# A change to a kernel

A Trainium2 kernel in raw Bass. Each change is traced through the code before it is run; then its result is given, and at the end why.

## The inputs

From the reference program:

~~~python
D_MODEL = 1024
BATCH = 1
SEQ = 256
DEPTH = 2
NSA_HEADS = 8
NSA_GROUPS = 2
NSA_HPG = NSA_HEADS // NSA_GROUPS
NSA_DK = 64
NSA_DV = 64
CMP_BLOCK = 32
CMP_STRIDE = 16
SLC_BLOCK = 64
N_SELECT = 16
WINDOW = 512
MLA_HEADS = 8
MLA_NOPE = 64
MLA_ROPE = 32
MLA_V = 64
MLA_Q_RANK = 384
MLA_KV_RANK = 256
ROPE_THETA = 10000.0
D_FF = 2816
N_MOD = 9
Q_BLOCK = 128
NORM_EPS = 1e-6
IN_SPLITS = (
    NSA_HEADS * NSA_DK,
    NSA_GROUPS * NSA_DK,
    NSA_GROUPS * NSA_DV,
    NSA_GROUPS * NSA_DK,
    NSA_GROUPS * NSA_DV,
    NSA_GROUPS * NSA_DK,
    NSA_GROUPS * NSA_DV,
    3 * NSA_HEADS,
    MLA_Q_RANK,
    MLA_KV_RANK,
    MLA_ROPE,
    2 * D_MODEL,
)
IN_TOTAL = sum(IN_SPLITS)
N_MIXERS = 2
N_A_LAYERS = (DEPTH + 1) // 2
N_B_LAYERS = DEPTH // 2
RMS_EPS = 1e-6
LRU_WIDTH = D_MODEL
LRU_HEADS = 4
LRU_BLOCK = LRU_WIDTH // LRU_HEADS
CONV_WIDTH = 4
LRU_C = 8.0
RWKV_HEAD = 64
RWKV_HEADS = D_MODEL // RWKV_HEAD
DECAY_LORA = 64
AAA_LORA = 64
GATE_LORA = 128
def setup_inputs(seed=0):
    out = dict(first_inputs(seed))
    for name, value in second_inputs(seed + 1).items():
        if name != "x":
            out[name + "_2"] = value
    return out
def setup_inputs(seed=0):
    import zlib
    import numpy as np
    out = dict(_drawn_inputs(seed))
    spreads = {}
    factors = {'cmpk_pe': 3.374,
     'mla_q_norm': 8.0,
     'mla_kv_norm': 5.332,
     'a_conv_b_2': 2.81,
     'a_gate_b_2': 8.0,
     'b_w1_2': 8.0,
     'b_w2_2': 8.0,
     'b_a0_2': 2.907,
     'b_a1_2': 2.999,
     'b_a2_2': 3.08,
     'b_gn_b_2': 33.685,
     'a_b_in_2': 3.126,
     'b_gn_g_2': 2.667}
    for name, (base, spread) in spreads.items():
        noise = np.random.default_rng([zlib.crc32(name.encode()), seed]).standard_normal(out[name].shape)
        drawn = base * np.exp(spread * noise) if base else spread * noise
        out[name] = __import__('jax').numpy.asarray(drawn.astype(out[name].dtype))
    for name, factor in factors.items():
        out[name] = (out[name] * factor).astype(out[name].dtype)
    return out
~~~

## The kernel

This version passes the check below. Parts that the changes do not touch are left out, as marked.

~~~python
import numpy as np
import concourse.bass as bass
from concourse import mybir
from contextlib import ExitStack
F32 = mybir.dt.float32
F32R = mybir.dt.float32r
BF16 = mybir.dt.bfloat16
ALU = mybir.AluOpType
ACT = mybir.ActivationFunctionType
AX = mybir.AxisListType
D = 1024
S = 256
KT = D // 128
# ... lines 14 to 18 left out
BW = 1024
# ... lines 20 to 35 left out
def offsets(cols):
    at, out = 0, {}
# ... lines 38 to 43 left out
CONST2, NCONST2 = offsets(CONST2_COLS)
CONSTB, NCONSTB = offsets(CONSTB_COLS)
SMALL, NSMALL = offsets(SMALL_COLS)
# ... lines 47 to 60 left out
class Lane:
# ... lines 62 to 70 left out
    def op(self, fn, *toks):
        self.wait(*toks)
        self.code.append(lambda e: fn(e).then_inc(self.count.sem, 1))
        return self.count.up()
    def dma(self, out, in_, done, *toks):
        self.wait(*toks)
        self.code.append(lambda e: e.dma_start(out, in_).then_inc(done.sem, 16))
        return done.up(16)
    def last(self):
        return (self.count, self.count.n)
# ... lines 81 to 83 left out
class Ring:
    def __init__(self, bufs, free=None):
        self.bufs = bufs
        self.free = [free] * len(bufs)
        self.i = -1
    def next(self):
        self.i = (self.i + 1) % len(self.bufs)
        return self.i, self.bufs[self.i], self.free[self.i]
def trunk_program(nc, wst, smalls, consts, consts1, consts2, constsb, x_t, mem_t, c_rows, ada_w, cmp_w, out_t, last=99):
    ctx = ExitStack()
    def sb(name, shape, dt=F32, scope=None):
        return (scope or ctx).enter_context(nc.sbuf_tensor(name, shape, dt))
# ... lines 96 to 98 left out
    def everyone():
        return [pe.last(), act.last(), dve.last(), pool.last()]
    def mm(out, lhsT, rhs, start, stop, *toks):
        return pe.op(lambda e: e.matmul(out, lhsT, rhs, start=start, stop=stop, skip_group_check=True), *toks)
    def turn(out, in_, *toks, rows=0, lower=False):
        k = in_.shape[0]
        idn = ident[rows:rows + k, rows:rows + k]
        if lower:
            return mm(out, in_, idn, True, True, *toks)
        return pe.op(lambda e: e.transpose(out, in_, idn), *toks)
    def fn(out, in_, func, *toks, bias=None, scale=None, accum=None):
        kw = {}
        if bias is not None:
            kw["bias"] = bias
        if scale is not None:
            kw["scale"] = scale
        if accum is not None:
            kw["accum_out"] = accum
        return act.op(lambda e: e.activation(out, in_, func, **kw), *toks)
    def copy(out, in_, *toks, scale=None):
        return fn(out, in_, ACT.Copy, *toks, scale=scale)
    def vcopy(out, in_, *toks):
        return dve.op(lambda e: e.tensor_copy(out, in_), *toks)
    def tt(out, a, b, op, *toks):
        return dve.op(lambda e: e.tensor_tensor(out, a, b, op), *toks)
    def ts(out, a, s1, op0, *toks, s2=None, op1=None):
        if op1 is None:
            return dve.op(lambda e: e.tensor_scalar(out, a, s1, None, op0), *toks)
        return dve.op(lambda e: e.tensor_scalar(out, a, s1, s2, op0, op1), *toks)
    def stt(out, a, s, b, op0, op1, *toks, accum=None):
        if accum is not None:
            return dve.op(lambda e: e.scalar_tensor_tensor(out, a, s, b, op0, op1, accum_out=accum), *toks)
        return dve.op(lambda e: e.scalar_tensor_tensor(out, a, s, b, op0, op1), *toks)
    def zero(out, *toks, value=0.0):
        return pool.op(lambda e: e.memset(out, value), *toks)
    MUL, ADD, SUB, MAX = ALU.mult, ALU.add, ALU.subtract, ALU.max
    small = sb("small", [128, NSMALL])
    const = sb("const", [128, NCONST])
    X = sb("X", [128, KT, S])
    Uh, Ul = sb("Uh", [128, KT, S], F32R), sb("Ul", [128, KT, S], F32R)
    raw = sb("raw", [128, RAW_SLOTS, BW])
    whi = sb("whi", [128, SPLIT_SLOTS, BW], F32R)
    wlo = sb("wlo", [128, SPLIT_SLOTS, BW], F32R)
    T3 = sb("T3", [128, 3, S])
    SQ = sb("SQ", [128, 3, S])
# ... lines 144 to 149 stand in the diff
    bfree = [None] * 8
    def sm(name, j, n=1):
        at, w = SMALL[name]
        return small[:, at + j:at + j + n]
    ident, ones = const[:, 0:128], const[:, 128:256]
    ld_small, ld_const, ld_const1, ld_const2, ld_constb, ld_x, ld_mem, ld_c = (count(n) for n in (
        "ld_small", "ld_const", "ld_const1", "ld_const2", "ld_constb", "ld_x", "ld_mem", "ld_c"))
    t_const = sp.dma(const[:], consts, ld_const)
    t_tabs = zero(tabs[:], value=0.0)
    t_eps = [zero(eps[:, 0:1], value=1e-6), zero(eps[:, 1:2], value=64e-5)]
    raw_done = [count(f"raw{i}") for i in range(RAW_SLOTS)]
    order = []
    at = {"block": -1, "col": BW, "split": 0, "load": 0}
    loaded, split, used = {}, {}, {}
    def load_blocks(upto):
        while at["load"] < min(upto, NBLOCKS):
# ... lines 166 to 177 left out
    def weight(key, width=128):
        if at["col"] + width > BW:
            if at["block"] >= 0:
                used[at["block"]] = pe.last()
            at["block"] += 1
            at["col"] = 0
            order.append([])
            split_blocks(at["block"] + SPLIT_SLOTS)
        b, c = at["block"], at["col"]
        order[b].append((key, c, width))
        at["col"] += width
        s = b % SPLIT_SLOTS
        return whi[:, s, c:c + width], wlo[:, s, c:c + width], split[b]
    def mm3(out, w, xh, xl, start, stop, *toks):
        mm(out, w[0], xh, start, False, w[2], *toks)
        mm(out, w[0], xl, False, False)
        return mm(out, w[1], xh, False, stop)
# ... lines 195 to 198 left out
    def project(b, name, lead, m, xh, xl, nk, xt, half=0):
        for k in range(nk):
            t = mm3(PS[:, b, half * S:half * S + S], weight((name, lead, k, m)), xh[:, k, :], xl[:, k, :],
                    k == 0 and half == 0, k == nk - 1, xt[k], bfree[b] if k == 0 else None)
        return t
    def rms_root(parts, n, b, e=0, then=None):
        last_part = len(parts) - 1
        for i, (ap, t) in enumerate(parts):
            for j in range(2):
                p = mm(PS[:, b, 510 + j:511 + j], ap[:, j * 128:j * 128 + 128], ones[:, 0:1], j == 0 and i == 0,
                       i == last_part, t, bfree[b])
        q = fn(rs[:, 0:2], PS[:, b, 510:512], ACT.Sqrt, p, t_eps, rms_used[0], bias=eps[:, e:e + 1], scale=1.0 / n)
        if then is not None:
            table(then)
        r = dve.op(lambda e: e.reciprocal(rs[:, 2:4], rs[:, 0:2]), q)
        for j in range(2):
            d = ts(diag[:, j, :], ident, rs[:, 2 + j:3 + j], MUL, r, rms_used[0])
        return p, d
# ... lines 217 to 221 left out
    def table(func):
        table_tok[0] = fn(tabs[:, 1:2], tabs[:, 0:1], func, t_tabs, table_tok[0])
    table_tok = [None]
    rms_used = [None]
    t3 = Ring([T3[:, i, :] for i in range(3)])
    sq = Ring([SQ[:, i, :] for i in range(3)])
    def normed(b, rb, tok, mul, add, xh, xl, free, src=None, st=None):
        src = X if src is None else src
# ... lines 230 to 268 left out
        def add(self, ap, t, bias=None):
# ... lines 270 to 281 left out
    def fill(n=1):
        for _ in range(n):
            if fillers and next(fillers[0], None) is None:
                fillers.pop(0)
    def track(steps, tokens):
        for ready in steps:
# ... lines 288 to 290 left out
    def rms_of(squares_, n, b, then=None, between=()):
        n1, n2, n3 = between or (0, 0, 0)
        parts, i = squares_.done()
        fill(n1)
        p, d = rms_root(parts, n, b, then=then)
        sq.free[i] = p
# ... lines 297 to 305 left out
    def cn(name):
        at, w = CONST1[name]
        return const1[:, at:at + w]
    def cb(name):
        at, w = CONSTB[name]
# ... lines 311 to 355 left out
        parts = Squares()
# ... lines 357 to 361 left out
        ready = {}
# ... lines 363 to 386 left out
        ph = ExitStack()
# ... lines 388 to 410 left out
        parts = Squares()
# ... lines 412 to 445 left out
    def token_mix(l, ut, fence, parts_out):
        ph = ExitStack()
        def pb(name, shape, dt=F32):
            return sb(f"{name}_{l}", shape, dt, ph)
# ... lines 450 to 452 left out
        Ch, Cl = pb("Ch", [128, 5, S], F32R), pb("Cl", [128, 5, S], F32R)
        VL, VN = pb("VL", [128, 2, 512]), pb("VN", [128, 2, 280])
        Q, KC2, VC = pb("Q", [128, 4, S]), pb("KC", [128, 2, 272]), pb("VC", [16, 2, 64])
        KL, QL = pb("KL", [128, 4, S]), pb("QL", [128, 4, S])
        GT, st = pb("GT", [128, 2, 24]), pb("st", [128, 4, 2, 3])
# ... lines 458 to 467 left out
        KV = sgf[:, 2048:3076].rearrange("p (b s) -> p b s", b=4)
        BK = sgf[:, 3076:4036].rearrange("p (v i g n) -> p v i g n", v=2, i=16, g=2)
# ... lines 470 to 476 left out
        raw_t, parts = [], Squares()
# ... lines 478 to 520 left out
        sq.free[ik] = pk
        t_kz = tt(krz, PS[0:64, 2, 0:S], cn("krtab")[0:64, :], MUL, p_kr, fence)
        bfree[2] = t_kz
# ... lines 524 to 533 left out
        bfree[4] = t_rot
# ... lines 535 to 555 left out
        tg = ts(GT[:, 0, 0:24:3], GT[:, 0, 0:24:3], cn("rowmask"), MUL, tg)
# ... lines 557 to 574 left out
        bfree[6] = a
# ... lines 576 to 600 left out
        early = [fence, lat[2], lat[4], t_rot]
# ... lines 602 to 618 left out
        def latent_scores(i):
            s = i % 2 * 2
            for hd in range(2):
                P = Pb[:, s + hd, :]
# ... lines 623 to 672 left out
        def sparse_scores(j, qt):
            n, s = 1 + qt, j % 2 * 2
            for g in range(2):
                b, h = 4 + 2 * g, g * 4 + j
                rows = slice(g * 64, g * 64 + 64)
# ... lines 678 to 688 left out
                pv = Pb[:, s + g, :].rearrange("p (n c) -> p n c", n=2)
                e0 = fn(pv[:, 0, 256:272], PS[:, b, 256:272], ACT.Exp, m0, p_free[s + g], bias=st[:, 0, g, 0:1],
                        accum=st[:, 1, g, 0:1])
                for r in range(2):
                    e0 = fn(pv[:, 0:n, r * 128:r * 128 + 128], PS[:, b:b + n, r * 128:r * 128 + 128], ACT.Exp, m0,
                            bias=st[:, 0, g, 1 + r:2 + r], accum=st[:, 1, g, 1 + r:2 + r])
                bfree[b] = bfree[b + 1] = e0
                d = ts(st[:, 2, g, :], st[:, 1, g, :], 1.0, MAX, e0)
                r_ = dve.op(lambda e, o=st[:, 3, g, :], x=st[:, 2, g, :]: e.reciprocal(o, x), d)
# ... lines 698 to 704 left out
        def sparse_values(j, qt):
            n, s = 1 + qt, j % 2 * 2
            for g in range(2):
                pv = Pb[:, s + g, :].rearrange("p (n c) -> p n c", n=2)
# ... lines 709 to 771 left out
    def modulated(l, gs, parts, b, then, between=()):
# ... lines 773 to 777 left out
    parts = Squares()
# ... lines 779 to 781 left out
    for l in range(L):
        ut = modulated(l, 0, parts, 6, ACT.Silu)
        parts = swiglu(l, 1, ut, 2, everyone())
# ... lines 785 to 789 left out
        parts = Squares()
        token_mix(l, ut, everyone(), parts)
        u_free[0] = pe.last()
        stage += 1
        if stage >= last:
            break
        ut = modulated(l, 6, parts, 6, ACT.Silu)
        parts = swiglu(l, 2, ut, 8, everyone())
        u_free[0] = pe.last()
        stage += 1
        if stage >= last:
            break
    ada_upto(2 * 72)
    one.close()
# ... lines 804 to 810 stand in the diff
    def squared(i, t, parts):
        a = fn(TP[:, 2 * i:2 * i + 2, :], X[:, 2 * i:2 * i + 2, :], ACT.Square, t)
        parts += [(TP[:, 2 * i, :], a), (TP[:, 2 * i + 1, :], a)]
    def pre_norm(l, j, parts, b, then=None, between=(0, 0)):
        p, d = rms_root(parts, D, b, then=then)
        tp_free[0] = p
        fill(between[0])
        rb, p = rms_spread(b, d)
        u = normed(b, rb, p, gain(l, j), None, Uh, Ul, u_free[0])
        fill(between[1])
        return u
    def post_tile(l, j, m, ps, p, parts, bias=None, t_bias=None):
        g = gain(l, j)(m)
        if bias is None:
            fn(TP[:, m, :], ps, ACT.Identity, p, tp_free[0], scale=g)
            return parts.add(ps, p)
        fn(TP[:, m, :], ps, ACT.Identity, p, tp_free[0], t_bias, scale=g, bias=bias[1](m))
        return parts.add(ps, p, bias=bias[0](m))
    def post_norm(parts, b, t_last, between=(0, 0, 0)):
# ... lines 830 to 840 left out
    rb, p = rms_of(parts, D, 5)
    MX = TP
    ld_m2 = count("ld_m2")
    t_mx = pool.dma(MX[:], mem_t, ld_m2, tp_free[0])
    mt = mem_norm(MX, t_mx, Mh, Ml, 6, everyone())
    tp_free[0] = mt
    parts = []
    for i in range(4):
        for k in (2 * i, 2 * i + 1):
            d = stt(X[:, k, :], X[:, k, :], sm("final_norm", k), rb, MUL, MUL, p)
        act.wait(tp_free[0])
        squared(i, d, parts)
    bfree[5] = d
    def rglru(l, ut, fence):
# ... lines 855 to 862 stand in the diff
        h_gb, c_half, c_neg, gb = cols[:, 0:16], cols[:, 16:24], cols[:, 24:32], cols[:, 32:40]
        lam = sm("lambda", 0, 8)
        z, w, s = cols[:, 40:48], rs[:, 0:8], pb("srs", [128, 8])
        a = fn(z, lam, ACT.Abs, fence)
        a = fn(z, z, ACT.Exp, a, scale=-1.0)
        w = pb("wrs", [128, 8])
        d = ts(w[:], z, 2.0, ADD, a)
        d = dve.op(lambda e: e.reciprocal(w[:], w[:]), d)
        d = tt(s[:], z, w[:], MUL, d)
        d = tt(z, s[:], s[:], MUL, d)
        d = ts(w[:], z, 1.0 / 15, MUL, d, s2=1.0 / 13, op1=ADD)
        for n in (11, 9, 7, 5, 3, 1):
            d = tt(w[:], w[:], z, MUL, d)
            d = ts(w[:], w[:], 1.0 / n, ADD, d)
        d = stt(w[:], w[:], 2.0, s[:], MUL, MUL, d)
        d = ts(s[:], lam, -1.0, MUL, d, s2=0.0, op1=MAX)
# ... lines 879 to 882 left out
        t_cols = tt(gb, sm("b_out", 0, 8), sm("ln_gains", (l * 6 + 1) * 8, 8), MUL, d)
# ... lines 884 to 908 left out
        for m in range(KT):
# ... lines 910 to 914 left out
            R, I = RI[:, m % 2, 0, :], RI[:, m % 2, 1, :]
# ... lines 916 to 928 left out
        for i in range(4):
            r = slice(2 * i, 2 * i + 2)
            a = fn(M2[:, r, :], M2[:, r, :], ACT.Sqrt, tm, scale=0.25)
            d = tt(CV[:, r, :], CV[:, r, :], M2[:, r, :], MUL, a)
            flat2 = lambda x: x[:, r, :].rearrange("p m s -> p (m s)")
            d = dve.op(lambda e, o=flat2(M2), x=flat2(A), y=flat2(CV): e.tensor_tensor_scan(o, x, y, 0.0, MUL, ADD), d, z0)
            d = tt(M2[:, r, :], M2[:, r, :], Y[:, r, :], MUL, d, ty)
            a = copy(Uh[:, r, :], M2[:, r, :], d, u_free[0])
            d = tt(Ul[:, r, :], M2[:, r, :], Uh[:, r, :].bitcast(F32), SUB, a)
            hy += [d, d]
        tp_free[0] = d
        parts = Squares()
        for m in range(KT):
            b = m % 3
            p = project(b, "a_w_out", (0,), m, Uh, Ul, KT, hy)
            bfree[b] = post_tile(l, 1, m, PS[:, b, 0:S], p, parts,
                                 bias=(lambda m: sm("b_out", m), lambda m: gb[:, m:m + 1]), t_bias=t_cols)
        u_free[0] = pe.last()
        ph.close()
# ... lines 948 to 956 stand in the diff
            b = m % 2
            p = project(b, "c_w_q", (l,), m, Uh, Ul, KT, ut)
            tq[m] = copy(QC[:, m, :], PS[:, b, 0:S], p, fence, scale=1.0 / 16)
            bfree[b] = tq[m]
        def scores(h):
            b = 2 + h % 2
            for qt in range(2):
                for k in range(2):
                    p = mm(PS[:, b, qt * S:qt * S + S], QC[:, 2 * h + k, qt * 128:qt * 128 + 128], KM[:, 2 * h + k, :],
                           qt == 0 and k == 0, k == 1, tq[2 * h], tq[2 * h + 1], kv["k", 2 * h], kv["k", 2 * h + 1],
                           bfree[b] if qt == 0 else None)
            s = st[:, h, :, :]
            d = dve.op(lambda e, o=s[:, 0, :], x=PS[:, b, :].rearrange("p (q k) -> p q k", q=2):
                       e.tensor_reduce(o, x, AX.X, MAX, negate=True), p, fence)
            for qt in range(2):
                a = fn(P4[:, h, qt, :], PS[:, b, qt * S:qt * S + S], ACT.Exp, d, fence, bias=s[:, 0, qt:qt + 1],
# ... lines 973 to 978 left out
        def values(h):
# ... lines 980 to 994 left out
            src = PS[:, o, :].rearrange("p (m s) -> p m s", m=2)
# ... lines 996 to 1014 left out
        parts = Squares()
# ... lines 1016 to 1024 left out
    def mlp(l, ut, fence):
        ph = ExitStack()
# ... lines 1027 to 1043 left out
        parts = Squares()
        def down(c):
            hs, n = c % NH, UPT // 2
            for m in range(KT):
                b, half = 2 + m // 2, m % 2
                for kk in range(2):
                    p = mm3(PS[:, b, half * S:half * S + S], weight(("m_w_down", (l,), 2 * c + kk, m)), Hh[:, hs, kk, :],
                            Hl[:, hs, kk, :], c == 0 and kk == 0 and half == 0, c == n - 1, htok[c],
                            bfree[b] if c == 0 and half == 0 else None)
                if c == n - 1:
                    if m == 0:
                        table(ACT.Sqrt)
                    if half == 1:
                        for m_ in (m - 1, m):
                            t = post_tile(l, 5, m_, PS[:, b, (m_ % 2) * S:(m_ % 2) * S + S], p, parts)
                        bfree[b] = t
            hfree[hs] = p
        up(0)
        for c in range(1, UPT // 2):
            up(c)
            down(c - 1)
        down(UPT // 2 - 1)
        u_free[0] = pe.last()
# ... lines 1067 to 1093 stand in the diff
        hn = []
        for k in range(KT):
            v = stt(TP[:, k, :], X[:, k, :], gain(l, 0)(k), rb, MUL, MUL, p, tp_free[0])
            t0 = ts(XX[:, k, 0:1], TP[:, k, 0:1], -1.0, MUL, v, fence)
            hn.append(tt(XX[:, k, 1:S], TP[:, k, 0:S - 1], TP[:, k, 1:S], SUB, v, fence))
            if k == KT - 1:
                bfree[6] = v
        def mix(j, xh, xl, free):
            out, pend = [], None
            def rest(k, i, t, a):
                d = tt(xl[:, k, :], t, xh[:, k, :].bitcast(F32), SUB, a)
                t3.free[i] = d
                out.append(d)
            for k in range(KT):
                i, t, fr = t3.next()
                v = stt(t, XX[:, k, :], sm("mu", j * 8 + k), TP[:, k, :], MUL, ADD, hn[k], fr)
                a = copy(xh[:, k, :], t, v, free)
                if pend:
                    rest(*pend)
# ... lines 1113 to 1131 stand in the diff
        a2 = copy(lw[64:128, :], PS[64:128, 1, 0:S], pa, fr)
        bfree[0], bfree[1] = a, a2
        a3 = fn(lg, PS[:, 2, 0:S], ACT.Tanh, pg, fr2, scale=0.5)
        bfree[2] = a3
# ... lines 1136 to 1352 stand in the diff
                for s in list(steps):
                    if next(s, "end") == "end":
# ... lines 1355 to 1374 stand in the diff
        return out
    kv = {}
    kv_free = None
    stage = 7
    for l in range(L):
        if stage >= last:
            break
        if l == 0:
            keys = mem_keys(l, KM, VM, Mh, Ml, mt, 7, everyone())
        fillers.append(track(keys, kv))
        stage = 8 + 3 * l
        if l == 0:
            ut = pre_norm(l, 0, parts, 6, between=(1, 1))
            parts = rglru(l, ut, everyone())
        else:
            parts = rwkv(l, parts, everyone())
        parts = post_norm(parts, 6, act.last(), (1, 1, 1))
# ... lines 1392 to 1397 left out
        parts, kv_free = cross(l, ut, kv, everyone())
        parts = post_norm(parts, 6, act.last())
# ... lines 1400 to 1405 left out
        parts = mlp(l, ut, everyone())
        parts = post_norm(parts, 6, act.last())
# ... lines 1408 to 1433 left out
def constant_arrays():
    def maker(table, n):
        c = np.zeros((128, n), np.float32)
        def put(name, a):
            at, w = table[name]
# ... lines 1439 to 1442 left out
    c2, put2 = maker(CONST2, NCONST2)
# ... lines 1444 to 1451 left out
    scale = np.float32(96 ** -0.5)
# ... lines 1453 to 1483 left out
def weight_unit(i, key):
    name, lead, k = key[0], key[1], key[2]
    m = key[3] if len(key) > 3 else 0
    rows = slice(k * 128, k * 128 + 128)
    cols = slice(m * 128, m * 128 + 128)
# ... lines 1489 to 1534 left out
def small_array(i):
    a = np.zeros((128, NSMALL), np.float32)
    def put(name, v, j=0):
        at, _ = SMALL[name]
# ... lines 1539 to 1561 left out
def kernel(**inputs):
# ... lines 1563 to 1565 left out
    consts, consts1, consts2, constsb = constant_arrays()
# ... lines 1567 to 1592 left out
~~~

## The check

Each version is built for the chip and then run in the instruction-level simulator with its race detector on. The run must end, and the outputs must be finite and agree with the reference within bounds. A version can fail by a data race, a semaphore race, a deadlock, NaN or inf, wrong values, a read of memory that it has not written, or a refusal by the build. The simulator fills memory that was never written with NaN and refuses most reads of bytes that still belong to an earlier tile. The race detector takes semaphore waits and drains, with what follows from them, as order. Queue order serves between TensorE's matmuls and transposes, except in the row-tile case below; on another engine it does not order a compute instruction's write after an earlier compute instruction's read, whatever the distance. It also counts as data races, when nothing orders them, two engines on one PSUM bank and 32-partition quadrant, reads included; two matmuls from different row tiles of one tiling mode into one bank and quadrant; and two Pool instructions in which different Q7 cores both read or both write the same 16 partitions, the cores being counted from each operand's start partition. A wait on an engine's compute instruction covers its earlier compute instructions. Most reads of SBUF or PSUM bytes last written under another tensor's name are refused, padding included.

## Change 1, to the kernel above

~~~diff
--- before.py
+++ after.py
@@ -144,6 +144,7 @@
     ACC = sb("ACC", [128, S])
     diag = sb("diag", [128, 2, 128])
     rs = sb("rs", [128, 8])
+    rs2 = sb("rs2", [128, 16])
     eps = sb("eps", [128, 2])
     tabs = sb("tabs", [128, 2])
     PS = ctx.enter_context(nc.psum_tensor("PS", [128, 8, 512], F32))
@@ -804,7 +805,10 @@
     two = ExitStack()
     TP = sb("TP", [128, KT, S], F32, two)
     KM, VM = sb("KM", [128, KT, S], F32, two), sb("VM", [128, 2, D], F32, two)
-    Mh, Ml = sb("Mh", [128, KT, S], F32R, two), sb("Ml", [128, KT, S], F32R, two)
+    G3 = [sb(f"G3{i}", [128, KT, S], F32, two) for i in range(3)]
+    LWh, LWl = sb("LWh", [128, 2, S], F32R, two), sb("LWl", [128, 2, S], F32R, two)
+    mem = ExitStack()
+    Mh, Ml = sb("Mh", [128, KT, S], F32R, mem), sb("Ml", [128, KT, S], F32R, mem)
     tp_free = [everyone()]
     def gain(l, j):
         return lambda k: sm("ln_gains", (l * 6 + j) * 8 + k)
@@ -855,8 +859,8 @@
         ph = ExitStack()
         def pb(name, shape, dt=F32):
             return sb(name, shape, dt, ph)
-        CV, Ch, Cl = pb("CV", [128, KT, S]), pb("CVh", [128, KT, S], F32R), pb("CVl", [128, KT, S], F32R)
-        Y, A = pb("Yb", [128, KT, S]), pb("Ab", [128, KT, S])
+        CV, Y, A = G3
+        Ch, Cl = pb("CVh", [128, KT, S], F32R), pb("CVl", [128, KT, S], F32R)
         UB, RI = pb("UB", [128, 2, S + 4]), pb("RI", [128, 2, 2, S])
         cols = pb("cols", [128, 48])
         M2 = TP
@@ -948,9 +952,9 @@
         return parts
     def cross(l, ut, kv, fence):
         ph = ExitStack()
-        QC = sb(f"QC{l}", [128, KT, S], F32, ph)
-        P4 = sb(f"P4{l}", [128, 4, 2, S], F32, ph)
-        PT = sb(f"PT{l}", [128, 2, 512], F32, ph)
+        QC = G3[0]
+        P4 = G3[1][:, :, :].rearrange("p (h q) s -> p h q s", h=4)
+        PT = G3[2][:, 0:4, :].rearrange("p (n k) s -> p n (k s)", n=2)
         st = sb(f"cst{l}", [128, 4, 4, 2], F32, ph)
         tq, ts_, o_tok = {}, {}, []
         def q_tile(m):
@@ -1067,27 +1071,14 @@
         ph.close()
         return parts
     def rwkv(l, parts, fence):
-        ph = ExitStack()
-        def pb(name, shape, dt=F32):
-            return sb(name, shape, dt, ph)
-        XX = pb("XXs", [128, KT, S])
-        Bh, Bl = pb("Bh", [128, KT, S], F32R), pb("Bl", [128, KT, S], F32R)
-        Oh, Ol = pb("Oh", [128, KT, S], F32R), pb("Ol", [128, KT, S], F32R)
-        LWh, LWl = pb("LWh", [128, 2, S], F32R), pb("LWl", [128, 2, S], F32R)
-        cols = pb("rcols", [128, 24])
-        AR = pb("AR", [128, 2, 4, 128])
-        LB, BK = pb("LB", [128, 4, 128]), pb("BKt", [128, 4, 2, 64])
-        BN, SV, UV = pb("BN", [128, 2, 4, 64]), pb("SV", [128, 2, 4, 64]), pb("UV", [128, 2, 4, 64])
-        LT, XP, ZI, WB = pb("LT", [128, 4, 64]), pb("XP", [128, 2, 4, 64]), pb("ZI", [128, 4, 64]), pb("WB", [128, 64])
-        PC = pb("PC", [128, 2, 4])
-        const2 = pb("const2", [128, NCONST2])
-        t_const2 = pool.dma(const2[:], consts2, ld_const2, fence)
-        def c2(name):
-            at, w = CONST2[name]
-            return const2[:, at:at + w]
-        heads = c2("headones")
+        first = ExitStack()
+        XX = sb("XXs", [128, KT, S], F32, first)
+        Bh, Bl = sb("Bh", [128, KT, S], F32R, first), sb("Bl", [128, KT, S], F32R, first)
+        Ch, Cl = sb("Ch", [128, KT, S], F32R, first), sb("Cl", [128, KT, S], F32R, first)
+        R, K, V = G3
+        cols = rs2
         row = (slice(0, 64), slice(64, 128))
-        p, d = rms_root(parts, D, 6)
+        p, d = rms_root(parts, D, 6, then=ACT.Exp)
         tp_free[0] = p
         fill(1)
         rb, p = rms_spread(6, d)
@@ -1113,19 +1104,21 @@
                 pend = (k, i, t, a)
             rest(*pend)
             return out
+        fill(1)
         tw = mix(1, Bh, Bl, fence)
         fill(2)
         ta = mix(4, Uh, Ul, u_free[0])
+        fill(2)
         for k in range(KT):
             w = weight(("rw_l1", (), k))
             pw = mm3(PS[:, 0, 0:S], w, Bh[:, k, :], Bl[:, k, :], k == 0, k == KT - 1, tw[k], bfree[0] if k == 0 else None)
             pa = mm3(PS[:, 1, 0:S], w, Uh[:, k, :], Ul[:, k, :], k == 0, k == KT - 1, ta[k], bfree[1] if k == 0 else None)
+        tg = mix(5, Ch, Cl, fence)
+        tr = mix(0, Uh, Ul, pa)
         fill(2)
-        tg = mix(5, Oh, Ol, fence)
         for k in range(KT):
-            pg = mm3(PS[:, 2, 0:S], weight(("b_g1", (), k)), Oh[:, k, :], Ol[:, k, :], k == 0, k == KT - 1, tg[k],
+            pg = mm3(PS[:, 2, 0:S], weight(("b_g1", (), k)), Ch[:, k, :], Cl[:, k, :], k == 0, k == KT - 1, tg[k],
                      bfree[2] if k == 0 else None)
-        table(ACT.Exp)
         i, lw, fr = t3.next()
         j, lg, fr2 = t3.next()
         a = fn(lw[0:64, :], PS[0:64, 0, 0:S], ACT.Tanh, pw, fr)
@@ -1136,217 +1129,235 @@
         d = ts(lg, lg, 1.0, ADD, a3, s2=0.5, op1=MUL)
         lora = []
         for n, (src, t) in enumerate(((lw, a2), (lg, d))):
-            a = copy(LWh[:, n, :], src, t, fence)
+            a = copy(LWh[:, n, :], src, t, tp_free[0])
             lora.append(tt(LWl[:, n, :], src, LWh[:, n, :].bitcast(F32), SUB, a))
         t3.free[i], t3.free[j] = lora
-        tr = mix(0, Uh, Ul, pa)
         while fillers:
             fill()
-        kv_ready = pe.last()
-        tk = mix(2, Mh, Ml, kv_ready)
-        tv = mix(3, Bh, Bl, pw)
-        mixed = tv[-1]
+        mem_done = pe.last()
+        done_ = {}
+        def product(n, dst, xh, xl, tx):
+            for m in range(KT):
+                b = m % 3
+                p = project(b, "b_w_rkv", (n,), m, xh, xl, KT, tx)
+                bfree[b] = done_[n, m] = copy(dst[:, m, :], PS[:, b, 0:S], p, tp_free[0])
+        tk = mix(2, Bh, Bl, pw)
+        product(0, R, Uh, Ul, tr)
+        tv = mix(3, Ch, Cl, pg)
+        product(1, K, Bh, Bl, tk)
+        product(2, V, Ch, Cl, tv)
+        gemm_done = pe.last()
+        first.close()
+        mem.close()
+        ph = ExitStack()
+        def pb(name, shape, dt=F32):
+            return sb(name, shape, dt, ph)
+        const2 = pb("const2", [128, NCONST2])
+        LD, CL, P, IP, PM, TA, KK, T1, T2, sqt = (pb(n, [128, S])[:, :] for n in (
+            "LD", "CL", "Pd", "IP", "PM", "TA", "KKn", "T1", "T2", "sqt"))
+        BK = pb("BKt", [128, 4, 2, 64])
+        BH = pb("BH", [128, 4, 2, 64])
+        ZI, LT = pb("ZI", [128, 2, 128]), pb("LT", [128, 4, 64])
+        AR = [pb(f"AR{e}", [128, 2, 4, 128]) for e in range(2)]
+        LB = [pb(f"LB{e}", [128, 4, 128]) for e in range(2)]
+        BN, SV, UV = ([pb(f"{n}{e}", [128, 2, 4, 64]) for e in range(2)] for n in ("BN", "SV", "UV"))
+        XP = [pb(f"XP{e}", [128, 2, 2, 128]) for e in range(2)]
+        BO, GG = ([pb(f"{n}{e}", [128, S]) for e in range(2)] for n in ("BO", "GG"))
+        WB, PC = pb("WB", [128, 2, 64]), pb("PC", [128, 2, 4])
+        early, late = [mem_done, fence], [gemm_done, mem_done, tv[-1], fence]
+        t_const2 = pool.dma(const2[:], consts2, ld_const2, early)
+        def c2(name):
+            at, w = CONST2[name]
+            return const2[:, at:at + w]
+        heads = c2("headones")
         d = ts(cols[:, 0:8], sm("w0", 0, 8), 0.5, MUL, fence)
         t_cols = ts(cols[:, 8:16], sm("a0", 0, 8), 0.5, MUL, fence)
-        tpf = TP[:, :, :].rearrange("p k s -> p (k s)")
-        xxf = XX[:, :, :].rearrange("p k s -> p (k s)")
-        R, K, V, LD, CL, P, IP, PM = (tpf[:, n * 256:n * 256 + 256] for n in range(8))
-        TA, KK, T1, T2 = (xxf[:, n * 256:n * 256 + 256] for n in range(4))
-        GG = [xxf[:, 1024 + n * 256:1280 + n * 256] for n in range(2)]
-        BO = [xxf[:, 1536 + n * 256:1792 + n * 256] for n in range(2)]
-        BH = SQ[:, 0:2, :].rearrange("p a b -> p (a b)").rearrange("p (c n s) -> p c n s", c=4, n=2)
-        sqt = SQ[:, 2, :]
         ch = lambda x: x.rearrange("p (c s) -> p c s", c=4)
-        bank_done = {"g": None}
-        st = {"prep": fence, "chain": fence}
+        st = {"prep": early, "BK": early, 0: late, 1: late}
         ready, otok = {}, []
         def prep(m):
-            t, e = {}, m % 2
-            for k in range(KT):
-                t["r"] = mm3(PS[:, 0, 0:S], weight(("b_w_rkv", (0,), k, m)), Uh[:, k, :], Ul[:, k, :], k == 0, k == KT - 1,
-                             tr[k], bfree[0] if k == 0 else None)
-                if k == 3:
-                    yield
-            yield
-            for k in range(KT):
-                t["k"] = mm3(PS[:, 1, 0:S], weight(("b_w_rkv", (1,), k, m)), Mh[:, k, :], Ml[:, k, :], k == 0, k == KT - 1,
-                             tk[k], bfree[1] if k == 0 else None)
-                if k == 3:
-                    yield
+            e, old = m % 2, st["prep"]
+            r_, k_, v_ = R[:, m, :], K[:, m, :], V[:, m, :]
             w = weight(("rw_l2", (), 0, m))
             wa, wb = ((w[0][r], w[1][r], w[2]) for r in row)
-            pw_ = mm3(PS[:, 0, S:2 * S], wa, LWh[0:64, 0, :], LWl[0:64, 0, :], False, True, lora[0])
-            pa_ = mm3(PS[:, 1, S:2 * S], wb, LWh[64:128, 0, :], LWl[64:128, 0, :], False, True, lora[0])
-            old = [st["prep"], mixed]
-            tw_ = fn(LD, PS[:, 0, S:2 * S], ACT.Tanh, pw_, old, t_cols, bias=cols[:, m:m + 1], scale=0.5)
-            t["R"] = copy(R, PS[:, 0, 0:S], t["r"], old)
-            bfree[0] = t["R"]
-            ta_ = fn(TA, PS[:, 1, S:2 * S], ACT.Tanh, pa_, old, t_cols, bias=cols[:, 8 + m:9 + m], scale=0.5)
-            t["K"] = copy(K, PS[:, 1, 0:S], t["k"], old)
-            bfree[1] = t["K"]
+            mm3(PS[:, 0, 0:S], wa, LWh[0:64, 0, :], LWl[0:64, 0, :], True, True, lora[0], bfree[0])
+            pg_ = mm3(PS[:, 0, S:2 * S], weight(("b_g2", (), 0, m)), LWh[:, 1, :], LWl[:, 1, :], False, True, lora[1])
+            pa_ = mm3(PS[:, 1, 0:S], wb, LWh[64:128, 0, :], LWl[64:128, 0, :], True, True, lora[0], bfree[1])
+            tw_ = fn(LD, PS[:, 0, 0:S], ACT.Tanh, pg_, old, t_cols, bias=cols[:, m:m + 1], scale=0.5)
+            kk = ts(KK, k_, sm("k_k", m), MUL, done_[1, m], old)
+            ta_ = fn(TA, PS[:, 1, 0:S], ACT.Tanh, pa_, old, t_cols, bias=cols[:, 8 + m:9 + m], scale=0.5)
+            s = fn(sqt, KK, ACT.Square, kk, old)
             d = ts(LD, LD, 1.0, ADD, tw_, s2=-0.5 * float(np.exp(-0.5)), op1=MUL)
+            yield
+            pn = mm(PS[:, 1, S:2 * S], heads, sqt, False, True, s, ta_, t_const2)
             cl = dve.op(lambda e: e.tensor_tensor_scan(CL, c2("chunkmask"), LD, 0.0, MUL, ADD), d, old, t_const2)
-            kk = ts(KK, K, sm("k_k", m), MUL, t["K"], old)
-            s = fn(sqt, KK, ACT.Square, kk, old)
+            d = tt(T1, CL, LD, SUB, cl, old)
             pexp = fn(P, CL, ACT.Exp, cl, old)
             iexp = fn(IP, CL, ACT.Exp, cl, old, scale=-1.0)
-            d = tt(T1, CL, LD, SUB, cl, old)
             mexp = fn(PM, T1, ACT.Exp, d, old)
             ka = ts(TA, TA, 1.0, ADD, ta_, s2=0.5, op1=MUL)
+            n = fn(T2, PS[:, 1, S:2 * S], ACT.Sqrt, pn, old)
+            bfree[1] = n
+            table(ACT.Exp)
+            d = ts(T1, TA, 1.0, SUB, ka, mexp, s2=sm("k_a", m), op1=MUL)
+            kp = stt(k_, T1, 1.0, k_, ADD, MUL, d, kk)
+            d = stt(T1, r_, sm("r_k", m), k_, MUL, MUL, kp, done_[0, m])
             yield
-            for k in range(KT):
-                t["v"] = mm3(PS[:, 2, 0:S], weight(("b_w_rkv", (2,), k, m)), Bh[:, k, :], Bl[:, k, :], k == 0, k == KT - 1,
-                             tv[k], bfree[2] if k == 0 else None)
-                if k == 3:
-                    yield
-            pg_ = mm3(PS[:, 2, S:2 * S], weight(("b_g2", (), 0, m)), LWh[:, 1, :], LWl[:, 1, :], False, True, lora[1])
-            t["V"] = copy(V, PS[:, 2, 0:S], pg_, old)
-            t["G"] = copy(GG[e], PS[:, 2, S:2 * S], pg_, old, st.get(("o", m - 2)))
-            bfree[2] = t["G"]
-            pn = mm(PS[:, 3, 0:S], heads, sqt, True, True, s, t_const2, bfree[3])
-            n = fn(T2, PS[:, 3, 0:S], ACT.Sqrt, pn, old)
-            d = ts(T2, T2, 1e-12, MAX, n)
-            d = dve.op(lambda e: e.reciprocal(T2, T2), d)
-            kk = tt(KK, KK, T2, MUL, d, s)
-            table(ACT.Exp)
-            yield
-            d = ts(T1, TA, 1.0, SUB, ka, mexp, s2=sm("k_a", m), op1=MUL)
-            kp = stt(K, T1, 1.0, K, ADD, MUL, d)
-            d = stt(T1, R, sm("r_k", m), K, MUL, MUL, kp, t["R"])
-            pn = mm(PS[:, 3, S:2 * S], heads, T1, False, True, d)
-            t["B"] = tt(BO[e], V, PS[:, 3, S:2 * S], MUL, pn, t["V"], st.get(("o", m - 2)))
-            bfree[3] = t["B"]
+            gcopy = copy(GG[e][:], PS[:, 0, S:2 * S], pg_, st[e])
+            pn = mm(PS[:, 0, 0:S], heads, T1, True, True, d, gcopy)
+            n = ts(T2, T2, 1e-12, MAX, n)
+            n = dve.op(lambda e: e.reciprocal(T2, T2), n)
+            kk = tt(KK, KK, T2, MUL, n, s)
             b = tt(T2, KK, TA, MUL, kk, ka)
             for h, (kb, kk_) in enumerate(((0, 1), (1, 0))):
                 r = row[h]
-                d = tt(BK[r, :, kb, :], ch(T2[r]), ch(IP[r]), MUL, b, iexp, st["chain"])
-                d = tt(BK[r, :, kk_, :], ch(K[r]), ch(IP[r]), MUL, kp, iexp, st["chain"])
-            pc = vcopy(PC[:, e, :], ch(P)[:, :, 63], pexp, st["chain"])
-            t["BK"], t["KK"], t["P"], t["PM"] = d, kk, pexp, mexp
-            t["PC"] = pc
-            ready[m] = t
-        def chain(m):
-            t, e = ready[m], m % 2
-            old = st["chain"]
+                bk = tt(BK[r, :, kb, :], ch(T2[r]), ch(IP[r]), MUL, b, iexp, st["BK"])
+                bk = tt(BK[r, :, kk_, :], ch(k_[r]), ch(IP[r]), MUL, kp, iexp, st["BK"])
+                d = stt(AR[e][r, h, :, 0:64], ch(KK[r]), -1.0, ch(PM[r]), MUL, MUL, kk, mexp, st[e])
+                d = tt(AR[e][r, h, :, 64:128], ch(r_[r]), ch(P[r]), MUL, done_[0, m], pexp, st[e])
+            yield
             for h in range(2):
-                r = row[h]
-                d = stt(AR[r, h, :, 0:64], ch(KK[r]), -1.0, ch(PM[r]), MUL, MUL, t["KK"], t["PM"], old)
-                d = tt(AR[r, h, :, 64:128], ch(R[r]), ch(P[r]), MUL, t["R"], t["P"], old)
-            bh = tt(BH, BK[:, :, :, :], PC[:, e, :].unsqueeze(2).unsqueeze(3).broadcast_to((128, 4, 2, 64)), MUL, t["BK"], t["PC"], old)
-            z = [zero(SV[row[h], h, 0, :], old) for h in range(2)]
+                for c in range(4):
+                    pv = turn(PS[row[1 - h], 2, c * 64:c * 64 + 64], V[row[h], m, c * 64:c * 64 + 64], done_[2, m],
+                              bfree[2] if c == 0 else None, rows=h * 64, lower=h == 0)
+            z = [zero(SV[e][row[h], h, 0, :], st[e]) for h in range(2)]
             for h in range(2):
                 r = row[h]
                 for c in range(4):
-                    p = mm(PS[:, 4 + h, c * 128:c * 128 + 128], BK[r, c, :, :].rearrange("p n s -> p (n s)"), AR[r, h, c, :],
-                           c == 0, True, d, t["BK"], bfree[4 + h] if c == 0 else None)
-                g = PS[:, 4 + h, :].rearrange("p (c t) -> p c t", c=4)
+                    p = mm(PS[:, 3 + h, c * 128:c * 128 + 128], BK[r, c, :, :].rearrange("p n s -> p (n s)"), AR[e][r, h, c, :],
+                           c == 0, True, d, bk, bfree[3 + h] if c == 0 else None)
+                g = PS[:, 3 + h, :].rearrange("p (c t) -> p c t", c=4)
                 mask = c2("gmask").unsqueeze(1).broadcast_to((128, 4, 128))
                 o = row[1 - h]
-                d1 = tt(LB[r, :, :], g[r], mask[r], MUL, p, old)
-                d2 = tt(AR[o, h, :, :], g[o], mask[o], MUL, p, old)
-                bfree[4 + h] = d2
-                for c in range(4):
-                    pv = turn(PS[o, 6, c * 64:c * 64 + 64], V[r, c * 64:c * 64 + 64], t["V"], bfree[6] if c == 0 else None,
-                              rows=h * 64, lower=h == 0)
+                d1 = tt(LB[e][r, :, :], g[r], mask[r], MUL, p, st[e])
+                d2 = tt(AR[e][o, h, :, :], g[o], mask[o], MUL, p, st[e])
+                bfree[3 + h] = d2
+                if h == 0:
+                    pc = vcopy(PC[:, e, :], ch(P)[:, :, 63], pexp, st[e])
+                    bh = tt(BH[:], BK[:], PC[:, e, :].unsqueeze(2).unsqueeze(3).broadcast_to((128, 4, 2, 64)), MUL, bk, pc,
+                            st["BK"], late)
+            bo = tt(BO[e][:], v_, PS[:, 0, 0:S], MUL, pn, done_[2, m], st[e])
+            bfree[0] = bo
             yield
             for h in range(2):
-                o = row[1 - h]
-                vsrc = PS[o, 6, 0:S].rearrange("p (c i) -> p c i", c=4)
-                tv1 = copy(SV[o, h, :, :], vsrc, pv, old)
-                tv2 = copy(UV[o, h, :, :], vsrc, pv, old)
-                bfree[6] = tv2
-            for h, b in ((0, 7), (1, 4)):
+                vsrc = PS[row[1 - h], 2, 0:S].rearrange("p (c i) -> p c i", c=4)
+                copy(SV[e][row[1 - h], h, :, :], vsrc, pv, st[e])
+                tv2 = copy(UV[e][row[1 - h], h, :, :], vsrc, pv, st[e])
+            bfree[2] = tv2
+            for h, b in ((0, 2), (1, 3)):
                 for c in range(4):
                     p = turn(PS[:, b, c * 64:c * 64 + 64], BH[row[h], c, :, :].rearrange("p n s -> p (n s)"), bh,
                              bfree[b] if c == 0 else None, rows=h * 64)
-                tn = copy(BN[:, h, :, :], PS[:, b, 0:S].rearrange("p (c i) -> p c i", c=4), p, old)
+                tn = copy(BN[e][:, h, :, :], PS[:, b, 0:S].rearrange("p (c i) -> p c i", c=4), p, st[e])
                 bfree[b] = tn
-            bh_done = p
-            lt = tt(LT[:], LB[:, :, 0:64], c2("eye64").unsqueeze(1).broadcast_to((128, 4, 64)), ADD, d1)
-            lvl = lambda n: c2("lvl")[:, n * 64:n * 64 + 64].unsqueeze(1).broadcast_to((128, 4, 64))
-            xt = tt(XP[:, 1, :, :], LT[:], lvl(0), MUL, lt, old)
+            st["BK"] = [p, bh]
+            st["prep"] = [bo, d, bk, tv2, pn, bh]
+            ready[m] = {"z": z, "lb": d1, "ar": [d, d2], "sv": tv2, "bn": tn, "pc": pc, "bo": bo, "g": gcopy}
+        lt_free = [late, late]
+        def inverse(m):
+            t, e = ready[m], m % 2
+            lvl = lambda n: c2("lvl")[:, n * 64:n * 64 + 64].unsqueeze(1).broadcast_to((128, 2, 64))
+            two_ = lambda x: x.rearrange("p (c s) -> p c s", c=2)
+            xp, lt = [None, None], [None, None]
+            for f in range(2):
+                b, c0 = 4 + f, 2 * f
+                lt[f] = tt(LT[:, c0:c0 + 2, :], LB[e][:, c0:c0 + 2, 0:64], c2("eye64").unsqueeze(1).broadcast_to((128, 2, 64)), ADD,
+                           t["lb"], lt_free[f])
+                xt = tt(two_(XP[e][:, f, 1, :]), LT[:, c0:c0 + 2, :], lvl(0), MUL, lt[f], st[e])
+                for c in range(2):
+                    for h in range(2):
+                        r = row[h]
+                        p = turn(PS[r, b, c * 64:c * 64 + 64], XP[e][r, f, 1, c * 64:c * 64 + 64], xt, bfree[b], rows=h * 64,
+                                 lower=h == 1)
+                x = copy(XP[e][:, f, 0, :], PS[:, b, 0:128], p, st[e])
+                bfree[b] = x
+                xp[f] = [x, xt]
+            yield
+            for n in range(1, 6):
+                zi = [None, None]
+                for f in range(2):
+                    b = 4 + f
+                    for c in range(2):
+                        for h in range(2):
+                            r = row[h]
+                            p = mm(PS[r, b, 256 + c * 64:320 + c * 64], LT[r, 2 * f + c, :], XP[e][r, f, 0, c * 64:c * 64 + 64], c == 0,
+                                   True, xp[f], lt[f], bfree[b] if c == 0 else None)
+                    zi[f] = tt(two_(ZI[:, f, :]), two_(PS[:, b, 256:384]), lvl(n), MUL, p, lt_free[f])
+                    if n == 5:
+                        lt_free[f] = p
+                yield
+                for f in range(2):
+                    b = 4 + f
+                    for c in range(2):
+                        for h in range(2):
+                            r, s = row[h], slice(c * 64, c * 64 + 64)
+                            if n < 5:
+                                p = mm(PS[r, b, c * 64:c * 64 + 64], XP[e][r, f, 1, s], ZI[r, f, s], c == 0, True, zi[f])
+                            p = mm(PS[r, b, 128 + c * 64:192 + c * 64], ZI[r, f, s], XP[e][r, f, 1, s], c == 0 and n == 5, True, zi[f])
+                    if n < 5:
+                        x = copy(XP[e][:, f, :, :], PS[:, b, 0:256].rearrange("p (n s) -> p n s", n=2), p)
+                    else:
+                        x = copy(XP[e][:, f, 1, :], PS[:, b, 128:256], p)
+                        lt_free[f] = [lt_free[f], p]
+                    bfree[b] = x
+                    xp[f] = [x]
+                yield
+            ready[m]["x"] = xp
+        def states(m):
+            t, e = ready[m], m % 2
+            s_tok = t["z"]
+            ar, lb, sv, uv = AR[e], LB[e], SV[e], UV[e]
             for c in range(4):
                 for h in range(2):
-                    r = row[h]
-                    p = turn(PS[r, 4, c * 64:c * 64 + 64], XP[r, 1, c, :], xt, bfree[4], rows=h * 64, lower=h == 1)
-            x = copy(XP[:, 0, :, :], PS[:, 4, 0:S].rearrange("p (c s) -> p c s", c=4), p, old)
-            bfree[4] = x
-            xp = [x, xt]
-            yield
-            for n in range(1, 6):
-                for c in range(4):
-                    for h in range(2):
-                        r = row[h]
-                        p = mm(PS[r, 5, c * 64:c * 64 + 64], LT[r, c, :], XP[r, 0, c, :], c == 0, True, xp, lt,
-                               bfree[5] if c == 0 else None)
-                zi = tt(ZI[:], PS[:, 5, 0:S].rearrange("p (c s) -> p c s", c=4), lvl(n), MUL, p, old)
-                bfree[5] = zi
-                yield
-                for c in range(4):
-                    for h in range(2):
-                        r = row[h]
-                        if n < 5:
-                            p = mm(PS[r, 4, c * 64:c * 64 + 64], XP[r, 1, c, :], ZI[r, c, :], c == 0, True, zi,
-                                   bfree[4] if c == 0 else None)
-                        p = mm(PS[r, 4, S + c * 64:S + c * 64 + 64], ZI[r, c, :], XP[r, 1, c, :], c == 0 and n == 5, True, zi,
-                               bfree[4] if c == 0 else None)
-                old = p
-                ps = PS[:, 4, :].rearrange("p (n c s) -> p n c s", n=2, c=4)
-                if n < 5:
-                    x = copy(XP[:, :, :, :], ps, p)
-                else:
-                    x = copy(XP[:, 1, :, :], ps[:, 1], p)
-                bfree[4] = x
-                xp = [x]
-                yield
-            s_tok, sv = z, [tv1, d2]
-            for c in range(4):
-                for h in range(2):
-                    r = row[h]
-                    p = mm(PS[r, 5, 0:64], AR[:, h, c, 0:64], SV[:, h, c, :], True, True, sv, s_tok, bfree[5])
-                a = copy(WB[:], PS[:, 5, 0:64], p)
-                for h in range(2):
-                    r = row[h]
-                    p = mm(PS[r, 5, 64:128], XP[r, 1, c, :], WB[r, :], False, True, a, xp)
-                ua = copy(UV[row[0], 0, c, :], PS[row[0], 5, 64:128], p, st["chain"])
-                ub = vcopy(UV[row[1], 1, c, :], PS[row[1], 5, 64:128], p, st["chain"])
-                bfree[5] = [ua, ub]
+                    p = mm(PS[row[h], 6, 0:64], ar[:, h, c, 0:64], sv[:, h, c, :], True, True, t["sv"], t["ar"], s_tok, bfree[6])
+                a = copy(WB[:, 0, :], PS[:, 6, 0:64], p)
                 yield
                 for h in range(2):
-                    r = row[h]
-                    if c < 3:
-                        p = mm(PS[r, 6, 0:64], BN[:, h, c, :], UV[:, h, c, :], True, True, ua, ub, tn, tv2, bfree[6])
+                    r, s = row[h], slice(c % 2 * 64, c % 2 * 64 + 64)
+                    p = mm(PS[r, 6, 64:128], XP[e][r, c // 2, 1, s], WB[r, 0, :], False, True, a, t["x"])
+                ua = copy(uv[row[0], 0, c, :], PS[row[0], 6, 64:128], p, t["sv"])
+                ub = vcopy(uv[row[1], 1, c, :], PS[row[1], 6, 64:128], p, t["sv"])
+                bfree[6] = [ua, ub]
+                yield
                 if c < 3:
-                    s_tok = [stt(SV[row[h], h, c + 1, :], SV[row[h], h, c, :], PC[row[h], e, c:c + 1], PS[row[h], 6, 0:64], MUL, ADD,
-                                 p, z) for h in range(2)]
+                    for h in range(2):
+                        p = mm(PS[row[h], 6, 128:192], BN[e][:, h, c, :], uv[:, h, c, :], False, True, ua, ub, t["bn"])
+                    s_tok = [stt(sv[row[h], h, c + 1, :], sv[row[h], h, c, :], PC[row[h], e, c:c + 1], PS[row[h], 6, 128:192], MUL,
+                                 ADD, p, t["pc"], s_tok) for h in range(2)]
                     bfree[6] = s_tok
                 for h in range(2):
                     r = row[h]
                     o = PS[r, 7, c * 64:c * 64 + 64]
-                    mm(o, SV[:, h, c, :], AR[:, h, c, 64:128], c == 0, False, bfree[7] if c == 0 else None)
-                    p = mm(o, UV[r, h, c, :], LB[r, c, 64:128], False, True, ua, ub)
+                    mm(o, sv[:, h, c, :], ar[:, h, c, 64:128], c == 0, False, bfree[7] if c == 0 else None)
+                    p = mm(o, uv[r, h, c, :], lb[r, c, 64:128], False, True, ua, ub)
                 yield
-            st["chain"] = [p, bh_done]
             i, y, fr = t3.next()
-            j, q, fr2 = t3.next()
             y_ = copy(y, PS[:, 7, 0:S], p, fr)
+            st[e] = [p, s_tok, ua, ub]
+            yield
             p = mm(PS[:, 7, S:2 * S], heads, y, False, True, y_)
             yc = stt(y, PS[:, 7, S:2 * S], -1.0 / 64, y, MUL, ADD, p)
+            j, q, fr2 = sq.next()
             s = fn(q, y, ACT.Square, yc, fr2)
             yield
             p = mm(PS[:, 7, 0:S], heads, q, True, True, s, yc)
             a = fn(q, PS[:, 7, 0:S], ACT.Sqrt, p, bias=eps[:, 1:2], scale=1.0 / 64)
             bfree[7] = a
             table(ACT.Exp)
+            yield
             d = dve.op(lambda e: e.reciprocal(q, q), a)
             d = stt(y, y, sm("gn_g", m), q, MUL, MUL, d)
-            d = stt(y, y, sm("gn_b", m), BO[e], ADD, ADD, d, t["B"])
-            d = tt(y, y, GG[e], MUL, d, t["G"])
-            a = copy(Oh[:, m, :], y, d, pg)
-            d = tt(Ol[:, m, :], y, Oh[:, m, :].bitcast(F32), SUB, a)
-            t3.free[i] = t3.free[j] = d
-            st["o", m] = d
+            d = stt(y, y, sm("gn_b", m), BO[e][:], ADD, ADD, d, t["bo"])
+            d = tt(y, y, GG[e][:], MUL, d, t["g"])
+            a = copy(Uh[:, m, :], y, d, gemm_done)
+            yield
+            d = tt(Ul[:, m, :], y, Uh[:, m, :].bitcast(F32), SUB, a)
+            st[e] = st[e] + [d]
+            t3.free[i] = sq.free[j] = d
             otok.append(d)
+        def in_turn(*steps):
+            for s in steps:
+                yield from s
         def together(*steps):
             steps = list(steps)
             while steps:
@@ -1355,20 +1366,13 @@
                         steps.remove(s)
         together(prep(0))
         for m in range(KT):
-            chain_m = chain(m)
-            next(chain_m)
-            st["prep"] = everyone()
-            if m + 1 < KT:
-                together(chain_m, prep(m + 1))
-            else:
-                together(chain_m)
+            together(in_turn(inverse(m), states(m)), *([prep(m + 1)] if m + 1 < KT else []))
         tp_free[0] = everyone()
-        sq.free = [everyone()] * 3
         out = Squares()
         table(ACT.Sqrt)
         for m in range(KT):
             b = m % 3
-            p = project(b, "b_w_o", (0,), m, Oh, Ol, KT, otok)
+            p = project(b, "b_w_o", (0,), m, Uh, Ul, KT, otok)
             bfree[b] = post_tile(l, 1, m, PS[:, b, 0:S], p, out)
         u_free[0] = pe.last()
         ph.close()
~~~

### Trace

**Step 1. The hunks in order.**
- `rs2` [128,16] is added.
- `G3` (three [128,8,256] F32 tensors) and `LWh, LWl` enter scope `two`. `Mh, Ml` move to their own scope `mem`, on top.
- `rglru` takes `CV, Y, A` from `G3`. `cross` takes `QC`, `P4`, `PT` as views of `G3`.
- `rwkv` opens with scope `first` (XX, Bh, Bl, Ch, Cl). `R, K, V = G3`, `cols = rs2`, and the Exp table load moves into `rms_root`.
- The mixes keep their order but move among the matmuls. The r, k, v products run whole, into banks 0 to 2.
- `first` and `mem` close, then `ph` opens with doubled AR, LB, BN, SV, UV, XP, BO and GG.
- `prep` is rewritten on banks 0 to 4. `chain` splits into `inverse` (banks 4 and 5) and `states` (banks 6 and 7).
- The driver interleaves `inverse(m)`, `states(m)` with `prep(m + 1)`. The output goes through `Uh, Ul`.

**Step 2. Scopes and space.** Are the closes last-in first-out? `mem` is entered after `G3`, and `first` after `mem`; `first.close()` precedes `mem.close()`, and `ph` opens after both. `while fillers: fill()` runs before `mem_done = pe.last()`, so filler reads of `Mh, Ml` precede reuse. In `rwkv`, the old sum above `two` and the new peak (`first` 40 KiB, G3 24, LW 4, Mh/Ml 16, TP/KM/VM 24, together 108 KiB) differ by about 2 KiB, taking the column widths of `const2` as roughly 960. The `mlp` peak grows by 28 KiB, and its allocations are left out, so no total can be formed.

**Step 3. Views in `cross`.** `G3[1]` as "p (h q) s" with h=4 gives [128,4,2,256]. `G3[2][:, 0:4, :]` as "p n (k s)" gives [128,2,512]. Shapes match the removed tensors. The QC and P4 writes carry `fence`; the writer of PT is left out.

**Step 4. Mixes and products.** `tr = mix(0, Uh, Ul, pa)` overwrites Uh after `pa`, its last reader. `Ch, Cl` are rewritten after `pg`, and Bh after `pw`. Inside `mix`, the low half waits on the copy, which waited on `free`. In `product`, the copy into `G3` waits on `p`, a PE instruction that transitively follows the fence through `hn`. Nothing is open there.

**Step 5. First writers of the new names.** AR: rows `r` get both 64-column halves, rows `o` come from the masked `g`. SV: zero for block 0 and the copies, with blocks 1 to 3 from `states`. UV: the copies plus `ua` and `ub`. XP: `f,1` by the level-0 product, `f,0` by the copy. ZI and LT are full, BK has all four quarters, and WB is read only at index 0. All are written under their own names before the first read.

**Step 6. A weight held across another `weight` call.** `w = weight(("rw_l2", ...))` is used by `wa`, then `weight(("b_g2", ...))` is called, then `wb` is used. If that call advances the block, `used[...] = pe.last()` predates the `wb` matmuls and the next split could overwrite them. Whether a boundary falls there depends on earlier column counts whose lines are left out. It stays possible, not shown.

**Step 7. Banks 0 and 1 in `prep`.** `wa` starts bank 0, `pg_` goes to columns 256 on without start, and `tw_` waits `pg_`. The later start into bank 0 waits `gcopy`, which follows `tw_` on ACT and waits for its own read. Bank 1's `pn` waits `ta_`. `bfree[0] = bo` and `bfree[1] = n` close both.

**Step 8. Bank 4: who uses it?** `prep` writes `PS[:, 3 + h, c * 128:c * 128 + 128]`, so h=1 is bank 4, columns 0 to 511, all partitions. `inverse` has `b = 4 + f`, so f=0 is also bank 4. The removed code kept `prep` on 0 to 3 and `chain` on 4 to 7. Only `bfree[4]` now separates the two generators.

The interleaving for m=0, by the yields:
- Trip 1: `inverse(0)` start (transposes, `bfree[4] = x`); `prep(1)` up to the LD scale.
- Trip 2: n=1 first half; `prep(1)` up to the `r_k` product.
- Trip 3: n=1 second half, ending `bfree[b] = x`; `prep(1)` up to the AR writes.
- Trip 4: n=2 first half; `prep(1)` transposes of V and the score matmuls in banks 3 and 4.
- Trip 5: n=2 second half.

**Step 9. Trip 4 in detail.** The n=2 first half writes bank 4, columns 256 to 383, then DVE reads it: `zi[f] = tt(two_(ZI[:, f, :]), two_(PS[:, b, 256:384]), lvl(n), MUL, p, lt_free[f])`. No line there sets `bfree[b]`; the removed code had `bfree[5] = zi`. So `bfree[4]` is still the ACT copy `x` of n=1.

Then `prep(1)` issues the h=1 matmul with waits `d, bk, bfree[3 + h] if c == 0`. `d` and `bk` are DVE instructions from trip 3, issued before `zi`. `bfree[4]` is the ACT copy from trip 3. c=2 starts at column 256, exactly the columns `zi[0]` reads.

Does another PE wait cover `zi`? The f=1 matmuls of trip 4 wait `xp[1]`, `lt[1]` and `bfree[5]`, all older. The V transposes wait `done_[2, m]` and `bfree[2]`, the ACT copy `tn` of `prep(0)`. The h=0 scores wait `d, bk, bfree[3]`, also older. No wait on a DVE instruction as late as `zi[0]` reaches PE before the h=1 write. The DVE read and the PE write of bank 4 are therefore unordered, at the same columns and quadrants. The Trainium skill's PSUM page says that a TensorE write and a VectorE read on one bank and quadrant at once raise a collision, and that a semaphore must guard them by bank and quadrant.

**Step 10. Trip 5, the mirror case.** `p = mm(PS[r, b, c * 64:c * 64 + 64], ..., c == 0, True, zi[f])` waits only `zi`, where the removed code also waited `bfree[4]`. `prep(1)` has just queued `d1` and `d2` for h=1, which read `g` in bank 4 after `zi` on DVE. The PE write to columns 0 to 255 is not ordered after them, so the scores may be overwritten before masking. This is a second unordered pair.

**Step 11. Remaining places.** In `states`, each reuse of bank 6 waits `bfree[6]` or the producing copies: `a` before columns 64 to 127, `ua, ub` before 128 to 191. Bank 7 goes from `y_` to the head sums in order, and its next use waits `bfree[7] = a`. Bank 5 is used by `inverse` alone. `st["prep"]` and `st[e]` are set before the following `prep` reads them.

**Step 12. Weighing.** The bank 4 pair of step 9 lies in the first interleaved round and depends on no timing for being unordered, so the detector should meet it there. Wrong values would be a consequence. Step 6 and the unseen `mlp` space are lesser and undecided. The forecast is a data race on PSUM bank 4 between `zi` and the h=1 score matmuls.

Verdict before the run: it fails with a data race (chance of passing: 4 in 100).

### Result

The version failed with a data race.

~~~text
PsumBankConflict: PSUM bank conflict (core 0): PE WRITE(PS) and the earlier DVE READ(PS) both use PSUM bank 4, partitions 0-31, and nothing orders them: the earlier instruction is DVE instruction #2102 and engine PE is only synchronized with DVE instructions through #2101.
Prior Instruction I-10202 : DVE TensorTensor wait:S[pe]>=13726 out=[dt.float32@ZI_set:[[256, 128], [1, 128]]] in=[dt.float32@PS_set+2304:[[4096, 128], [1, 128]], dt.float32@const2_set+640:[[960, 128], [0, 2], [1, 64]]] op=AluOpType.mult  update:S[dve]++1
Current Instruction I-26025 :  PE Matmult out=[dt.float32@PS_set+2048:[[4096, 128], [1, 128]]] in=[dt.float32@AR1_set+66048:[[1024, 64], [1, 128]], dt.float32@BKt_set+32768:[[512, 64], [1, 128]]] start_tensor_calc=True stop_tensor_calc=True tile_size=(64, 128) tile_position=(64, 0)  update:S[pe]++1
~~~

## Trying a fix

Step 9 found this. The earlier DVE read `PS_set+2304` is `zi[0]` at bank 4, column 256; the PE write `PS_set+2048` is the c=0, h=1 score, with `AR1` and `tile_position=(64, 0)` marking `prep(1)`. Step 10's mirror needs `bfree[b]` too; step 6's early weight release is the same slip.

~~~diff
--- before.py
+++ after.py
@@ -1182,6 +1182,6 @@
             wa, wb = ((w[0][r], w[1][r], w[2]) for r in row)
             mm3(PS[:, 0, 0:S], wa, LWh[0:64, 0, :], LWl[0:64, 0, :], True, True, lora[0], bfree[0])
+            pa_ = mm3(PS[:, 1, 0:S], wb, LWh[64:128, 0, :], LWl[64:128, 0, :], True, True, lora[0], bfree[1])
             pg_ = mm3(PS[:, 0, S:2 * S], weight(("b_g2", (), 0, m)), LWh[:, 1, :], LWl[:, 1, :], False, True, lora[1])
-            pa_ = mm3(PS[:, 1, 0:S], wb, LWh[64:128, 0, :], LWl[64:128, 0, :], True, True, lora[0], bfree[1])
             tw_ = fn(LD, PS[:, 0, 0:S], ACT.Tanh, pg_, old, t_cols, bias=cols[:, m:m + 1], scale=0.5)
             kk = ts(KK, k_, sm("k_k", m), MUL, done_[1, m], old)
@@ -1283,5 +1283,5 @@
                             p = mm(PS[r, b, 256 + c * 64:320 + c * 64], LT[r, 2 * f + c, :], XP[e][r, f, 0, c * 64:c * 64 + 64], c == 0,
                                    True, xp[f], lt[f], bfree[b] if c == 0 else None)
-                    zi[f] = tt(two_(ZI[:, f, :]), two_(PS[:, b, 256:384]), lvl(n), MUL, p, lt_free[f])
+                    zi[f] = bfree[b] = tt(two_(ZI[:, f, :]), two_(PS[:, b, 256:384]), lvl(n), MUL, p, lt_free[f])
                     if n == 5:
                         lt_free[f] = p
@@ -1293,6 +1293,6 @@
                             r, s = row[h], slice(c * 64, c * 64 + 64)
                             if n < 5:
-                                p = mm(PS[r, b, c * 64:c * 64 + 64], XP[e][r, f, 1, s], ZI[r, f, s], c == 0, True, zi[f])
-                            p = mm(PS[r, b, 128 + c * 64:192 + c * 64], ZI[r, f, s], XP[e][r, f, 1, s], c == 0 and n == 5, True, zi[f])
+                                p = mm(PS[r, b, c * 64:c * 64 + 64], XP[e][r, f, 1, s], ZI[r, f, s], c == 0, True, zi[f], bfree[b])
+                            p = mm(PS[r, b, 128 + c * 64:192 + c * 64], ZI[r, f, s], XP[e][r, f, 1, s], c == 0 and n == 5, True, zi[f], bfree[b])
                     if n < 5:
                         x = copy(XP[e][:, f, :, :], PS[:, b, 0:256].rearrange("p (n s) -> p n s", n=2), p)
~~~

Scores now wait for `zi[0]`, and the second half waits for `d2`. No bank 4 value lives across a yield in either generator, so passing the bank back and forth loses nothing. Every token is issued before its wait, so no cycle arises. Both halves of the `rw_l2` weight are read before the next `weight` call, whose order is unchanged. Later rounds, which the race hid, and space in the left-out `mlp` lines remain the risk; a pass is likelier than not. Chance of passing: 77 in 100.

The patched version passed the check.

The run confirms that `bfree[b]` orders bank 4 between `inverse` and `prep`: a cure, though the patched version was not run on a chip. The h=1 scores and `inverse`'s f=0 work now take turns in bank 4; in bank 5 the added wait only repeats `zi`. "step 6's early weight release is the same slip" guesses at left-out lines: no run shows a block boundary between those calls, so the swap is unproven.

## Why change 1 failed

The rule comes from the Trainium skill's PSUM page: accesses of two engines to one bank and quadrant must not run at once, whatever the columns, and semaphore waits, direct or through other instructions, keep them apart. In this kernel the free token of a shared bank, or another wait, must therefore cover the last access by another engine. Before the change, `prep` stayed in banks 0 to 3 and `chain` recorded its read with `bfree[5] = zi`. Results on a chip could be wrong: a read that collides mostly returns wrong data, and c=2 also overwrites columns 256 to 383.

The trace in hindsight. The forecast before change 1 was right, with the real cause. Step 9 decided it, and its account of the stale `bfree[4]` holds. The pair met first is c=0, columns 0 to 127, against the read of 256 to 383, so the detector needed no shared column.

The message's row length of 960 confirms the width assumed in step 2.

Step 10's second pair (`d1`, `d2` against the next bank 4 matmuls) was not reported; the patched version orders it through `bfree[b]` on the second-half matmuls. Steps 2, 3 and 6 leaned on left-out lines. The patched version keeps the places of steps 2 and 3 and passed, so neither failed this check. It reordered the place of step 6, so the runs leave open whether that one could fail.

To carry over. When a change interleaves two generators that used to have separate PSUM banks, list each one's banks again. For every shared bank, check that the free token, or another wait, covers the other generator's latest access from another engine.
